# A change to a kernel

A Trainium2 kernel in Tile. Each change is traced through the code before it is run; then its result is given, and at the end why.

## The inputs

From the reference program:

~~~python
D_MODEL = 1024
BATCH = 1
SEQ = 1024
DEPTH = 1
GRID_W = 64
HEAD_DIM = 64
N_HEADS_DIL = 8
N_HEADS_NA = 8
WIDTH_DIL = N_HEADS_DIL * HEAD_DIM
WIDTH_NA = N_HEADS_NA * HEAD_DIM
DIL_PATTERNS = ((128, 1), (512, 4), (2048, 16))
QUERY_BLOCK = 64
NA_ROWS_MAX = 8
NA_COLS = 16
T5_BUCKETS = 32
T5_MAX_DISTANCE = 1024
D_FF = 2816
CONV_WIDTH = 3
RMS_EPS = 1e-6
IN_SPLITS = (WIDTH_DIL, WIDTH_DIL, WIDTH_DIL, WIDTH_NA, WIDTH_NA, WIDTH_NA, D_MODEL, D_MODEL)
IN_COLS = sum(IN_SPLITS)
kernel_name = "hybrid_dilated_neighbourhood_gated_encoder"
_drawn_inputs = setup_inputs
def setup_inputs(seed: int = 0) -> dict:
    key = jax.random.key(seed)
    ks = jax.random.split(key, 20)
    f32 = jnp.float32
    nrm = lambda k, shape, s: (jax.random.normal(k, shape, f32) * s)
    return {
        "x": nrm(ks[0], (BATCH, SEQ, D_MODEL), 1.0),
        "c": nrm(ks[1], (BATCH, D_MODEL), 1.0),
        "w_ada": nrm(ks[2], (DEPTH, D_MODEL, 6 * D_MODEL), D_MODEL ** -0.5),
        "b_ada": nrm(ks[3], (DEPTH, 6 * D_MODEL), 0.02),
        "g_mix": 1.0 + nrm(ks[4], (DEPTH, D_MODEL), 0.02),
        "w_in": nrm(ks[5], (DEPTH, D_MODEL, IN_COLS), D_MODEL ** -0.5),
        "rel_bias": nrm(ks[6], (T5_BUCKETS, N_HEADS_DIL), 0.5),
        "na_rpb": nrm(ks[7], (DEPTH, N_HEADS_NA, 2 * NA_ROWS_MAX - 1, 2 * NA_COLS - 1), 0.5),
        "w_branch_dil": nrm(ks[8], (DEPTH, WIDTH_DIL, D_MODEL), WIDTH_DIL ** -0.5),
        "w_branch_na": nrm(ks[9], (DEPTH, WIDTH_NA, D_MODEL), WIDTH_NA ** -0.5),
        "w_out": nrm(ks[10], (DEPTH, D_MODEL, D_MODEL), D_MODEL ** -0.5),
        "g_ffn": 1.0 + nrm(ks[11], (DEPTH, D_MODEL), 0.02),
        "w_up": nrm(ks[12], (DEPTH, D_MODEL, 2 * D_FF), D_MODEL ** -0.5),
        "conv_w": nrm(ks[13], (DEPTH, CONV_WIDTH, 2 * D_FF), CONV_WIDTH ** -0.5),
        "conv_b": nrm(ks[14], (DEPTH, 2 * D_FF), 0.01),
        "w_down": nrm(ks[15], (DEPTH, D_FF, D_MODEL), D_FF ** -0.5),
        "g_final": 1.0 + nrm(ks[16], (D_MODEL,), 0.02),
    }
def setup_inputs(seed=0):
    import zlib
    import numpy as np
    out = dict(_drawn_inputs(seed))
    spreads = {}
    factors = {'g_mix': 8.0, 'g_ffn': 4.053, 'conv_b': 21.502, 'g_final': 8.289}
    for name, (base, spread) in spreads.items():
        noise = np.random.default_rng([zlib.crc32(name.encode()), seed]).standard_normal(out[name].shape)
        drawn = base * np.exp(spread * noise) if base else spread * noise
        out[name] = __import__('jax').numpy.asarray(drawn.astype(out[name].dtype))
    for name, factor in factors.items():
        out[name] = (out[name] * factor).astype(out[name].dtype)
    return out
~~~

## The kernel

This version passes the check below. Parts that the changes do not touch are left out, as marked.

~~~python
import contextlib
import math
import numpy as np
import concourse.bass as bass
from concourse import mybir
FT = mybir.dt.float32
FR = mybir.dt.float32r
AF = mybir.ActivationFunctionType
OP = mybir.AluOpType
PSUM = bass.MemoryType.PSUM
DRAM = bass.MemoryType.DRAM
S = 1024
D = 1024
KT = 8
FF = 22
EPS = 1e-6
NEG = -1e30
BIG = 3.0e38
G = 3
NA_T0 = (0, 2, 6, 10)
NA_NC = (6, 8, 8, 6)
def hybrid_encoder(tc, xT, c, w_ada, small, w_in, p1_bias, p23_bias, na_bias, ln2_mult, ident, w_br, w_out,
                   w_up, w_down, out):
    nc = tc.nc
    act, dve, pool, pe, sp = nc.scalar, nc.vector, nc.gpsimd, nc.tensor, nc.sync
    const = tc.alloc_tile_pool(name="const", bufs=1)
    wpool = tc.alloc_tile_pool(name="w", bufs=2)
    dram = tc.alloc_tile_pool(name="scr", bufs=1, space=DRAM)
    def f(ap):
        return ap.bitcast(FT)
    idt = const.tile([128, 128], FT, name="idt")
    sp.dma_start(idt, ident)
    sm = const.tile([128, 248], FT, name="sm")
    cs = const.tile([128, KT], FT, name="cs")
    sp.dma_start(cs, c)
    ones = const.tile([128, 1], FT, name="ones")
    dve.memset(ones, 1.0)
    ada = const.tile([128, 48], FT, name="ada")
    am1 = const.tile([128, KT], FT, name="am1")
    am2 = const.tile([128, KT], FT, name="am2")
    b_ada, g_mix, g_ffn, g_fin = sm[:, 0:48], sm[:, 48:56], sm[:, 56:64], sm[:, 64:72]
    conv = sm[:, 72:248].rearrange("p (j m) -> p j m", j=4)
    def split(raw, hi, lo, lo_eng):
        act.activation(hi, raw, AF.Copy)
        lo_eng.tensor_tensor(lo, raw, f(hi), OP.subtract)
    def w_load(src):
        raw = wpool.tile([128, KT, 128], FT, name="wraw")
        sp.dma_start(raw, src)
        return raw
    def w_split(raw, lo_eng):
        hi = wpool.tile([128, KT, 128], FR, name="whi")
        lo = wpool.tile([128, KT, 128], FR, name="wlo")
        split(raw, hi, lo, lo_eng)
        return hi, lo
    def weights(src, lo_eng):
        return w_split(w_load(src), lo_eng)
    def product(psum, w, moving, k0=0, n=KT, ks=None):
        whi, wlo = w
        for k in ks or range(n):
            mhi, mlo = moving(k)
            pe.matmul(psum, whi[:, k0 + k], mhi, start=k == 0, stop=False)
            pe.matmul(psum, whi[:, k0 + k], mlo, start=False, stop=False)
            pe.matmul(psum, wlo[:, k0 + k], mhi, start=False, stop=k == n - 1)
    halves = [slice(0, 512), slice(512, 1024)]
    hpool = tc.alloc_tile_pool(name="h", bufs=1, side="right")
    h = {}
    ps_g = tc.alloc_tile_pool(name="psg", bufs=2, space=PSUM)
    qkpool = tc.alloc_tile_pool(name="qk", bufs=3)
    def add_sums(pcol, sq, first):
        for t in range(4):
            pe.matmul(pcol[:, t:t + 1], sq[:, t * 128:(t + 1) * 128], ones, start=first and t == 0, stop=not first and t == 3,
                      skip_group_check=True)
    def rstd_of(pcol, n):
        r = wpool.tile([128, KT], FT, name="rs", bufs=2)
        dve.tensor_scalar(r[:, :n], pcol[:, :n], 1.0 / D, EPS, OP.mult, OP.add)
        act.activation(r[:, :n], r[:, :n], AF.Sqrt)
        dve.reciprocal(r[:, :n], r[:, :n])
        return r
    def bcast(r, psum_pool, tag, n=4):
        pb = psum_pool.tile([128, 512], FT, name="pbc", tag=tag)
        for t in range(n):
            pe.transpose(pb[:, t * 128:(t + 1) * 128], r[:, t:t + 1].to_broadcast([128, 128]), idt)
        return pb
    def h_tile(dtype=FR):
        return hpool.tile([128, 512], dtype, name="h", bufs=32)
    def ada_load(j):
        wt = []
        for t in range(KT):
            wt.append(work.tile([128, 512], FT, name="wada", bufs=14))
            sp.dma_start(wt[t], w_ada[j][:, t])
        return wt
    def ada_sums(parts):
        pa = ps_s.tile([128, 4], FT, name="pada", bufs=1)
        for i, (w, col) in enumerate(parts):
            for m in range(4):
                pe.matmul(pa[:, m:m + 1], w[:, m * 128:(m + 1) * 128], col, start=i + m == 0,
                          stop=i == len(parts) - 1 and m == 3, skip_group_check=True)
        return pa
    def ada_bias(j, pa):
        dve.tensor_tensor(ada[:, 4 * j:4 * j + 4], pa, b_ada[:, 4 * j:4 * j + 4], OP.add)
    def ada_rows(wt, ts, acc=None):
        for t in ts:
            if acc is None:
                acc = wt[t]
                dve.tensor_scalar(acc, acc, cs[:, t:t + 1], None, OP.mult)
            else:
                dve.scalar_tensor_tensor(acc, wt[t], cs[:, t:t + 1], acc, OP.mult, OP.add)
    def ada_rows_pool(wt, ts=range(3), acc=None):
        for t in ts:
            act.activation(wt[t], wt[t], AF.Copy, scale=cs[:, t:t + 1])
            if acc is None:
                acc = t
            else:
                pool.tensor_tensor(wt[acc], wt[acc], wt[t], OP.add)
    def ada_join(wt, a=3, b=0):
        dve.tensor_tensor(wt[a], wt[a], wt[b], OP.add)
    def ada_chunk(j, wt):
        ada_rows(wt, range(KT))
        ada_bias(j, ada_sums([(wt[0], ones)]))
    def x_load(hf):
        x = []
        for k in range(KT):
            x.append(work.tile([128, 512], FT, name="xl", bufs=1) if hf + k == KT else h_tile(FT))
            sp.dma_start(x[k], xT[k][:, halves[hf]])
        return x
    def squares(x, eng):
        accs = [work.tile([128, 512], FT, name="sq", bufs=2) for _ in range(2)]
        for k in range(KT):
            acc = accs[k // 4]
            sq = work.tile([128, 512], FT, name="mt", bufs=4) if k % 4 else acc
            act.activation(sq, x[k], AF.Square)
            if k % 4:
                eng[k // 4].tensor_tensor(acc, acc, sq, OP.add)
        pcol = ps_s.tile([128, KT], FT, name="pcol")
        add_sums(pcol, accs[0], True)
        add_sums(pcol, accs[1], False)
        return pcol
    def norm_bcast(pcol):
        return bcast(rstd_of(pcol, 4), ps_s, "pbc")
    def to_sbuf(pb):
        bc = work.tile([128, 512], FT, name="mt", bufs=4)
        act.activation(bc, pb, AF.Copy)
        return bc
    def scale_x(x, pb, bc, ks, e):
        for k in ks:
            e.tensor_tensor(x[k], x[k], pb if e is dve else bc, OP.mult)
    def modulate(x, hf, ks, lo_eng):
        for k in ks:
            a, b = am1[:, k:k + 1], ada[:, k:k + 1]
            hi, lo = h[hf, k] = h_tile(), h_tile()
            act.activation(hi, x[k], AF.Identity, bias=b, scale=a)
            t = work.tile([128, 512], FT, name="mt", bufs=4)
            dve.tensor_scalar(t, x[k], a, b, OP.mult, OP.add)
            lo_eng[k % 2].tensor_tensor(lo, t, f(hi), OP.subtract)
    def v_load(br, hv):
        return [w_load(w_in[(8, 20)[br] + 2 * hv + t]) for t in range(2)]
    def v_split(raws, lo_eng):
        hi = work.tile([128, KT, 256], FR, name="vwh")
        lo = work.tile([128, KT, 256], FR, name="vwl")
        for t in range(2):
            cc = slice(t * 128, t * 128 + 128)
            split(raws[t], hi[:, :, cc], lo[:, :, cc], lo_eng)
        return hi, lo
    va_s = dram.tile([S, 512], FT, name="vas")
    va_b = dram.tile([9, 128, 512], FT, name="vab")
    vb_c = dram.tile([S, 512], FT, name="vbc")
    vb_s = [dram.tile([64 * n, 512], FT, name=f"vb{cb}") for cb, n in enumerate(NA_NC)]
    g_scr = dram.tile([16, 128, S], FT, name="gs")
    o_scr = [dram.tile([4, 128, S], FT, name=n) for n in ("oa", "ob")]
    def v_product(st, w, p=None, ks=range(KT)):
        hi, lo = w
        p = ps_s.tile([128, 256], FT, name="pv", bufs=3) if p is None else p
        sc = slice(st % 4 * 128, st % 4 * 128 + 128)
        for k in ks:
            hhi, hlo = (t[:, sc] for t in h[st // 4, k])
            pe.matmul(p, hhi, hi[:, k], start=k == 0, stop=False)
            pe.matmul(p, hhi, lo[:, k], start=False, stop=False)
            pe.matmul(p, hlo, hi[:, k], start=False, stop=k == KT - 1)
        return p
    def v_out(br, hv, st, p):
        vs = work.tile([128, 256], FT, name="vs", bufs=3)
        act.activation(vs, p, AF.Copy)
        sp.dma_start((va_s, vb_c)[br][st * 128:st * 128 + 128, hv * 256:hv * 256 + 256], vs)
    work = tc.alloc_tile_pool(name="start", bufs=2, reuse_waits="tile")
    ps_s = tc.alloc_tile_pool(name="psst", bufs=1, space=PSUM, reuse_waits="tile")
    sig = work.tile([128, KT], FT, name="sig", bufs=1)
    act.activation(sig, cs, AF.Sigmoid)
    dve.tensor_tensor(cs, cs, sig, OP.mult)
    def am1_part(j):
        ks = slice(4 * j, 4 * j + 4)
        dve.scalar_tensor_tensor(am1[:, ks], ada[:, 8 + 4 * j:12 + 4 * j], 1.0, g_mix[:, ks], OP.add, OP.mult)
    with tc.manual_schedule(engines={e.engine for e in (sp, act, dve, pool, pe)}):
        x = [x_load(0)]
        sp.dma_start(sm, small)
        ada_w = {j: ada_load(j) for j in (2, 0)}
        qk_raw = [w_load(w_in[0]), w_load(w_in[4])]
        ada_w.update({j: ada_load(j) for j in (3, 1)})
        pcol = squares(x[0], (dve, dve))
        ada_rows(ada_w[2], range(2))
        pb = norm_bcast(pcol)
        ada_rows_pool(ada_w[2], range(2, 4))
        bc = to_sbuf(pb)
        ada_rows_pool(ada_w[2], (4,), 2)
        scale_x(x[0], pb, bc, range(4, 6), pool)
        ada_rows(ada_w[2], range(5, 7), ada_w[2][0])
        ada_join(ada_w[2], 0, 2)
        pa = ada_sums([(ada_w[2][7], cs[:, 7:8]), (ada_w[2][0], ones)])
        ada_rows_pool(ada_w[0])
        scale_x(x[0], pb, bc, range(6, 7), pool)
        scale_x(x[0], pb, bc, range(2), dve)
        ada_rows(ada_w[0], range(3, 6))
        ada_bias(2, pa)
        am1_part(0)
        ada_rows(ada_w[0], (6,), ada_w[0][3])
        ada_join(ada_w[0])
        ada_rows(ada_w[0], (7,), ada_w[0][3])
        pa = ada_sums([(ada_w[0][3], ones)])
        scale_x(x[0], pb, bc, range(2, 4), dve)
        qk_w = [w_split(raw, e) for raw, e in zip(qk_raw, (dve, pool))]
        ada_bias(0, pa)
        modulate(x[0], 0, range(4), (dve, dve))
        qk_psum = [ps_g.tile([128, 512], FT, name="pj") for _ in range(2)]
        for k in range(4):
            for p, w in zip(qk_psum, qk_w):
                product(p, w, lambda k: h[0, k], ks=[k])
        ada_rows_pool(ada_w[3])
        ada_rows(ada_w[3], range(3, 7))
        ada_join(ada_w[3])
        pa = ada_sums([(ada_w[3][7], cs[:, 7:8]), (ada_w[3][3], ones)])
        ada_rows_pool(ada_w[1])
        scale_x(x[0], pb, bc, range(7, 8), pool)
        ada_rows(ada_w[1], range(3, 7))
        v_raw = v_load(0, 0)
        x.append(x_load(1))
        v_w = v_split(v_raw, pool)
        ada_bias(3, pa)
        ada_join(ada_w[1])
        ada_rows(ada_w[1], (7,), ada_w[1][3])
        am1_part(1)
        pa = ada_sums([(ada_w[1][3], ones)])
        ada_bias(1, pa)
        modulate(x[0], 0, range(4, 8), (dve, dve))
        for k in range(4, 8):
            for p, w in zip(qk_psum, qk_w):
                product(p, w, lambda k: h[0, k], ks=[k])
        pvs = [v_product(0, v_w)]
        pcol = squares(x[1], (dve, pool))
        pvs.append(v_product(1, v_w, ks=range(4)))
        pb = norm_bcast(pcol)
        v_out(0, 0, 0, pvs[0])
        v_product(1, v_w, pvs[1], range(4, 8))
        bc = to_sbuf(pb)
        scale_x(x[1], pb, bc, range(0, 8, 2), dve)
        scale_x(x[1], pb, bc, range(1, 8, 2), pool)
        v_out(0, 0, 1, pvs[1])
        pvs += [v_product(st, v_w) for st in (2, 3)]
        modulate(x[1], 1, range(4), (dve, pool))
        for st in (2, 3):
            v_out(0, 0, st, pvs[st])
        modulate(x[1], 1, range(4, 8), (dve, pool))
        v_w = [v_w, v_split(v_load(0, 1), pool)]
        for j in (4, 5):
            ada_chunk(j, ada_load(j))
    def qk_tiles(br, pr, ws=None, ps=None):
        qt, kt = ((0, 4), (12, 16))[br]
        qs = [qkpool.tile([128, S], FR, name="qs") for _ in range(2)]
        ks = [qkpool.tile([128, S], FR, name="ks") for _ in range(2)]
        kl = qkpool.tile([128, S], FR, name="kl", bufs=2)
        qb = []
        def q_half(hf, w, p=None):
            cols = halves[hf]
            if p is None:
                p = ps_g.tile([128, 512], FT, name="pj")
                product(p, w, lambda k: h[hf, k])
            for i in range(2):
                a, b = slice(64 * i, 64 * i + 64), slice(64 - 64 * i, 128 - 64 * i)
                if br == 0:
                    parts = [(qs[i][:, cols], p)]
                else:
                    qv = qs[i].rearrange("p (c w r t) -> p r w c t", c=4, w=16, r=4)
                    pv = p.rearrange("p (r w c t) -> p r w c t", r=2, w=16, c=4)
                    parts = [(qv[:, cols.start // 256 + r], pv[:, r]) for r in range(2)]
                for d, pp in parts:
                    act.activation(d[a], pp[a], AF.Copy)
                    dve.tensor_tensor(d[b], pp[a], f(d[a]), OP.subtract)
        def q_blocks():
            for i in range(2):
                q = qkpool.tile([128, S], FR, name="qb", bufs=2)
                for r in range(4):
                    pool.tensor_scalar(q.rearrange("p (b r j) -> p r b j", b=8, r=4)[:, r],
                                       f(qs[i][:, 256 * r:256 * r + 256]).rearrange("p (b j) -> p b j", b=8), 1.0, None,
                                       OP.mult)
                qb.append(q)
        def k_half(hf, w, p=None):
            cols = halves[hf]
            if p is None:
                p = ps_g.tile([128, 512], FT, name="pj")
                product(p, w, lambda k: h[hf, k])
            for i in range(2):
                a, b = slice(64 * i, 64 * i + 64), slice(64 - 64 * i, 128 - 64 * i)
                act.activation(ks[i][a, cols], p[a], AF.Copy, scale=0.125)
                act.activation(ks[i][b, cols], p[a], AF.Copy, scale=0.125)
                dve.scalar_tensor_tensor(kl[a, cols], p[a], 0.125, f(ks[i][a, cols]), OP.mult, OP.subtract)
        if ws:
            for hf in range(2):
                q_half(hf, ws[0], None if hf else ps[0])
                k_half(hf, ws[1], None if hf else ps[1])
            q_blocks()
        else:
            w = weights(w_in[qt + pr], pool)
            for hf in range(2):
                q_half(hf, w)
            if br == 0:
                q_blocks()
            w = weights(w_in[kt + pr], pool)
            for hf in range(2):
                k_half(hf, w)
        return qs, ks, kl, qb
    def va_load(head, work):
        cc = slice(64 * head, 64 * head + 64)
        vr = work.tile([128, 17, 64], FT, name="vr", bufs=1)
        sp.dma_start(vr[:, 0:8], va_s.rearrange("(t p) n -> p t n", p=128)[:, :, cc])
        sp.dma_start(vr[:, 8:15], va_b[1:8].rearrange("j p n -> p j n")[:, :, cc])
        for x_, j in ((15, 0), (16, 8)):
            sp.dma_start(vr[0:64, x_], va_b[j, 0:64, cc])
        return vr
    def va_chunks(cc):
        v4 = va_s.rearrange("(r t) n -> r t n", r=4)[:, :, cc]
        for r in range(4):
            sp.dma_start(va_b[1:8, 32 * r:32 * r + 32, cc], v4[r, 16:240].rearrange("(j p) n -> j p n", p=32))
        for j, t0 in ((0, 0), (8, 240)):
            sp.dma_start(va_b[j, 0:64, cc].rearrange("(r p) n -> r p n", r=4), v4[:, t0:t0 + 16])
    def vb_load(head, work):
        cc = slice(64 * head, 64 * head + 64)
        vr = work.tile([128, 17, 64], FT, name="vr", bufs=1)
        for cb in range(4):
            n = NA_NC[cb]
            sp.dma_start(vr[:16 * n, 4 * cb:4 * cb + 4], vb_s[cb].rearrange("(g p) n -> p g n", g=4)[:, :, cc])
        return vr
    def vb_chunks(cc):
        for cb in range(4):
            t0, n = NA_T0[cb], NA_NC[cb]
            for r in range(4):
                sp.dma_start(vb_s[cb].rearrange("(w r t) n -> r w t n", r=4, t=n)[r, :, :, cc],
                             vb_c[256 * r:256 * r + 256, cc].rearrange("(w t) n -> w t n", t=16)[:, t0:t0 + n])
    qk = qk_tiles(0, 0, qk_w, qk_psum)
    for br in range(2):
        for hv in range(2):
            w = v_split(v_load(br, hv), pool) if br else v_w[hv]
            for st in range(8):
                if br + hv or st > 3:
                    v_out(br, hv, st, v_product(st, w))
            (va_chunks, vb_chunks)[br](slice(hv * 256, hv * 256 + 256))
            for j in range(2):
                jj = 4 + 4 * br + 2 * hv + j
                if jj > 5:
                    ada_chunk(jj, ada_load(jj))
    dve.scalar_tensor_tensor(am2, ada[:, 32:40], 1.0, g_ffn, OP.add, OP.mult)
    work.release()
    ps_s.release()
    ps_a = tc.alloc_tile_pool(name="psa", bufs=2, space=PSUM, reuse_waits="tile")
    def finish_o(po, dst):
        act.activation(dst, po[64:128], AF.Copy)
        dve.tensor_tensor(dst, po[0:64], dst, OP.add)
    def block_chunks(b):
        lo, hi = 32 * b - 16, 32 * b + 16
        if b == 0:
            return ((16, 48), (0, 16)), 192, 192
        if b == 7:
            return ((240, 256), (208, 240)), 0, 192
        return ((lo, hi), (hi, hi + 32)), 64, 256
    def attend_dil(pr, qk, work):
        qs, ks, kl, qb = qk
        u = [work.tile([128, S], FT, name=n) for n in ("u1", "u23")]
        st = work.tile([128, 2, 4, 8], FT, name="st")
        for i in range(2):
            head = 2 * pr + i
            a = slice(64 * i, 64 * i + 64)
            k4 = ks[i].rearrange("p (r t) -> p r t", r=4)
            l4 = kl.rearrange("p (r t) -> p r t", r=4)
            bt = work.tile([128, 768], FT, name="bias", bufs=2)
            sp.dma_start(bt[:, 0:384], p1_bias[head])
            sp.dma_start(bt[:, 384:768], p23_bias[head])
            pool.tensor_tensor(bt[:, 384:768], bt[:, 384:768], lnm, OP.add)
            vr = va_load(head, work)
            vv = work.tile([128, 17, 128], FR, name="vv")
            for m, cs_ in ((128, slice(0, 15)), (64, slice(15, 17))):
                act.activation(vv[:m, cs_, 0:64], vr[:m, cs_], AF.Copy)
                pool.tensor_tensor(vv[:m, cs_, 64:128], vr[:m, cs_], f(vv[:m, cs_, 0:64]), OP.subtract)
            def softmax(d, bias, pp, mi, li):
                dve.tensor_tensor_reduce(pp, d, bias, -1.0, BIG, OP.add, OP.min, mi)
                act.activation(pp, pp, AF.Exp, bias=mi, scale=-1.0, accum_out=li)
            def split_t(pt, m=128, c0=0, c1=512, tt=None):
                th, tl = tt or (work.tile([128, 512], FR, name="th", bufs=3), work.tile([128, 512], FR, name="tl", bufs=3))
                act.activation(th[:m, c0:c1], pt[:m, c0:c1], AF.Copy)
                dve.tensor_tensor(tl[:m, c0:c1], pt[:m, c0:c1], f(th[:m, c0:c1]), OP.subtract)
                return th, tl
            for r in range(4):
                s = ps_a.tile([128, 512], FT, name="S")
                P = work.tile([128, 2, 256], FT, name="P", bufs=5)
                for g in range(2):
                    d = s[:, 256 * g:256 * g + 256]
                    qc = slice(256 * r + 128 * g, 256 * r + 128 * g + 128)
                    kc = slice(256 * r, 256 * r + 256)
                    pe.matmul(d, qs[i][:, qc], ks[i][:, kc], start=True, stop=False)
                    pe.matmul(d, qs[i][a, qc], kl[a, kc], start=False, stop=True)
                    e = 2 * r + g
                    softmax(d, bt[:, 512 - 128 * g:768 - 128 * g], P[:, g], st[:, i, 2, e:e + 1], st[:, i, 3, e:e + 1])
                pt = ps_a.tile([128, 512], FT, name="T")
                for kc in range(2):
                    for g in range(2):
                        pe.transpose(pt[:, 256 * kc + 128 * g:256 * kc + 128 * g + 128],
                                     P[:, g, 128 * kc:128 * kc + 128], idt)
                tt = split_t(pt)
                if r % 2 == 0:
                    po = ps_a.tile([128, 512], FT, name="O")
                for kc in range(2):
                    for x_, t in enumerate(tt):
                        pe.matmul(po[:, 256 * (r % 2):256 * (r % 2) + 256], vv[:, 2 * r + kc],
                                  t[:, 256 * kc:256 * kc + 256], start=kc == 0 and x_ == 0, stop=kc == 1 and x_ == 1)
                if r % 2:
                    dst = u[1][a, 256 * r - 256:256 * r + 256]
                    finish_o(po, dst)
            at = {}
            po = [None, None]
            for n, bs in enumerate(((0, 7), (1, 2), (3, 4), (5, 6))):
                s = ps_a.tile([128, 512], FT, name="S")
                P = work.tile([128, 2, 256], FT, name="P", bufs=5)
                for x_, b in enumerate(bs):
                    chunks, off, w = block_chunks(b)
                    d = s[:, 256 * x_:256 * x_ + w]
                    qc = slice(128 * b, 128 * b + 128)
                    if w == 256:
                        (t0, _), (_, t1) = chunks
                        keys = [(d, slice(t0, t1), 32)]
                    else:
                        keys = [(d[:, c:c + 4 * (t1 - t0)], slice(t0, t1), t1 - t0)
                                for c, (t0, t1) in zip((0, 4 * (chunks[0][1] - chunks[0][0])), chunks)]
                    for dd, ts, t in keys:
                        pe.matmul(dd, qb[i][:, qc], k4[:, :, ts].rearrange("p r (c t) -> p c r t", t=t), start=True,
                                  stop=False)
                        pe.matmul(dd, qb[i][a, qc], l4[a, :, ts].rearrange("p r (c t) -> p c r t", t=t), start=False,
                                  stop=True)
                    softmax(d, bt[:, off:off + w], P[:, x_, :w], st[:, i, 0, b:b + 1], st[:, i, 1, b:b + 1])
                    at[b] = P[:, x_]
                if n == 0:
                    continue
                grp = ((0, 8, 1), (2, 3), (4, 5), (6, 7))[n - 1] if n < 3 else (4, 5, 6, 7)
                for js in ([grp] if n < 3 else [(4, 5), (6, 7)]):
                    pt = ps_a.tile([128, 512], FT, name="T")
                    c0, where = 0, {}
                    for j in js:
                        where[j] = c0
                        for b in (j - 1, j):
                            if 0 <= b < 8:
                                m = 64 if j in (0, 8) else 128
                                o = {(0, 0): 128, (0, 1): 0, (7, 7): 64, (7, 8): 0}.get((b, j), 128 * (j - b))
                                pe.transpose(pt[:m, c0:c0 + 128], at[b][:, o:o + m], idt)
# ... lines 459 to 464 left out
                    for j in js:
# ... lines 466 to 468 left out
                        for part in parts:
                            z = part[0] // 4
                            fresh = po[z] is None
                            if fresh:
                                po[z] = ps_a.tile([128, 512], FT, name="O")
# ... lines 474 to 482 left out
        xs = work.tile([128, 2, 2, 8], FT, name="xs")
        for r in range(4):
            for q in range(4):
                dve.tensor_copy(xs[32 * r:32 * r + 32, :, :, q:8:4], st[32 * q:32 * q + 32, :, 2:4, 2 * r:2 * r + 2])
        fa = work.tile([128, 2, 2, 8], FT, name="fa")
        fb = work.tile([128, 2, 2, 8], FT, name="fb")
        fl = work.tile([128, 2, 8], FT, name="fl")
        dve.tensor_tensor(fl, st[:, :, 0], xs[:, :, 0], OP.min)
        dve.tensor_tensor(fa[:, 0], fl, st[:, :, 0], OP.subtract)
        dve.tensor_tensor(fa[:, 1], fl, xs[:, :, 0], OP.subtract)
        act.activation(fa, fa, AF.Exp)
        dve.tensor_tensor(fb[:, 0], fa[:, 0], st[:, :, 1], OP.mult)
        dve.tensor_tensor(fb[:, 1], fa[:, 1], xs[:, :, 1], OP.mult)
        dve.tensor_tensor(fl, fb[:, 0], fb[:, 1], OP.add)
# ... lines 497 to 499 left out
        fx = work.tile([128, 2, 8], FT, name="fx")
# ... lines 501 to 503 left out
        for g, fac in ((0, fa[:, 0]), (1, fx)):
            for z in range(2):
                fw = work.tile([128, 4, 2, 64], FT, name="P", bufs=5)
                act.activation(fw, fac[:, :, 4 * z:4 * z + 4].rearrange("p i b -> p b i")
                               .rearrange("p b (i o) -> p b i o", o=1).to_broadcast([128, 4, 2, 64]), AF.Copy)
                pt = ps_a.tile([128, 512], FT, name="T")
# ... lines 510 to 518 left out
    def attend_na(pr, qk, work):
        qs, ks, kl, qb = qk
        oT = work.tile([128, S], FT, name="u1")
        for i in range(2):
            head = 2 * pr + i
            a = slice(64 * i, 64 * i + 64)
            kv, lv = (t.rearrange("p (r w t) -> p w r t", r=4, w=16) for t in (ks[i], kl))
            st = work.tile([128, 2, 8], FT, name="stb")
            vr = vb_load(head, work)
            vv = work.tile([128, 17, 128], FR, name="vv")
# ... lines 529 to 533 left out
            for cb in range(4):
                t0, n = NA_T0[cb], NA_NC[cb]
                kn = 48 * n
                bt = work.tile([128, 768], FT, name="bias", bufs=2)
                sp.dma_start(bt[:, :2 * kn], na_bias[head][:, col:col + 2 * kn])
                P = work.tile([128, 2, 384], FT, name="P", bufs=5)
                for R in range(2):
                    s = ps_a.tile([128, 512], FT, name="S")
# ... lines 542 to 548 left out
                    dve.tensor_tensor_reduce(pp, d, bt[:, kn * R:kn * R + kn], -1.0, BIG, OP.add, OP.min,
                                             st[:, 0, e:e + 1])
                    act.activation(pp, pp, AF.Exp, bias=st[:, 0, e:e + 1], scale=-1.0, accum_out=st[:, 1, e:e + 1])
                col += 2 * kn
                dve.reciprocal(st[:, 1, 2 * cb:2 * cb + 2], st[:, 1, 2 * cb:2 * cb + 2])
                for R in range(2):
                    pp = P[:, R, :kn]
                    (pool, dve)[R].tensor_scalar(pp, pp, st[:, 1, 2 * cb + R:2 * cb + R + 1], None, OP.mult)
                pn[cb] = P
            for pair in ((0, 3), (1, 2)):
                m = 16 * NA_NC[pair[0]]
                t3 = []
                spots = [[(cb, 0, 0), (cb, 1, 0), (cb, 1, 1), (cb, 3, 1)] for cb in pair]
                spots.append([(pair[0], 2, 0), (pair[0], 2, 1), (pair[1], 2, 0), (pair[1], 2, 1)])
                for sp4 in spots:
                    pt = ps_a.tile([128, 512], FT, name="T")
                    for x_, (cb, g, R) in enumerate(sp4):
                        pe.transpose(pt[:m, 128 * x_:128 * x_ + 128], pn[cb][:, R, m * (g - R):m * (g - R) + m], idt)
                    th = work.tile([128, 512], FR, name="th", bufs=3)
                    tl = work.tile([128, 512], FR, name="tl", bufs=3)
                    act.activation(th[:m], pt[:m], AF.Copy)
                    dve.tensor_tensor(tl[:m], pt[:m], f(th[:m]), OP.subtract)
                    t3.append((th, tl))
                po = ps_a.tile([128, 512], FT, name="O")
                for y, cb in enumerate(pair):
# ... lines 574 to 586 left out
    def gate_tile(t, work):
        w = weights(w_in[24 + t], pool)
        for hf, cols in enumerate(halves):
            p = ps_g.tile([128, 512], FT, name="pj")
            product(p, w, lambda k: h[hf, k])
            g = work.tile([128, 512], FT, name="gs")
            act.activation(g, p, AF.Copy)
            sp.dma_start(g_scr[t][:, cols], g)
    with tc.tile_pool(name="at", bufs=2, reuse_waits="tile") as work:
        lnm = work.tile([128, 384], FT, name="lnm", bufs=1)
# ... lines 597 to 607 left out
    ps = tc.alloc_tile_pool(name="ps", bufs=1, space=PSUM, reuse_waits="tile")
    mxpool = tc.alloc_tile_pool(name="mx", bufs=1, side="right", reuse_waits="tile")
    def half_tile(dtype=FT):
        return mxpool.tile([128, 512], dtype, name="x2", bufs=16)
    def load_x(src, hf, m):
        x = half_tile()
        sp.dma_start(x, src[m][:, halves[hf]])
        return x
    x2 = [[load_x(xT, hf, m) for m in range(KT)] for hf in range(2)]
    mpool = tc.alloc_tile_pool(name="mg", bufs=1, side="right", reuse_waits="tile")
    ms = [mpool.tile([128, KT, S], FR, name=n) for n in ("mhi", "mlo")]
    def o_operands(br, tp):
        o = [tp.tile([128, 4, S], FR, name=f"o{br}{n}") for n in ("hi", "lo")]
        for hf in range(2):
            for pr in range(4):
                raw = opool.tile([128, 512], FT, name="oraw", bufs=4)
                sp.dma_start(raw, o_scr[br][pr][:, halves[hf]])
                split(raw, o[0][:, pr, halves[hf]], o[1][:, pr, halves[hf]], dve)
        return o
    opool = tc.alloc_tile_pool(name="o", bufs=1, reuse_waits="tile")
    o = [o_operands(0, opool)]
    with tc.tile_pool(name="gate", bufs=1, reuse_waits="tile") as work:
        o.append(o_operands(1, work))
        for m in range(KT):
            w = weights(w_br[m], pool)
            for hf in range(2):
                sg = []
                for br in range(2):
                    g = work.tile([128, 512], FT, name="g", bufs=4)
                    sp.dma_start(g, g_scr[8 * br + m][:, halves[hf]])
                    act.activation(g, g, AF.Sigmoid)
                    p = ps.tile([128, 512], FT, name="pj", bufs=6)
                    product(p, w, lambda k: [t[:, k, halves[hf]] for t in o[br]], 4 * br, 4)
                    dve.tensor_tensor(g, p, g, OP.mult)
                    sg.append(g)
                dve.tensor_tensor(sg[0], sg[0], sg[1], OP.add)
                split(sg[0], ms[0][:, m, halves[hf]], ms[1][:, m, halves[hf]], dve)
    opool.release()
    def operand(t, hi, lo, lo_eng):
        act.activation(hi, t, AF.Copy)
        lo_eng.tensor_tensor(lo, t, f(hi), OP.subtract)
    STEPS = (("11", "B11"), ("S2", "T2"), ("S1", "T1"), ("S3", "T3"), ("12", "B21"), ("S4", "B22"), ("22", "T4"))
    names = tuple(b for _, b in STEPS)
    def a_operands(raw, n, work, st):
# ... lines 652 to 654 left out
        def pair(src, names, hi, lo):
            split(src, hi, lo, pool)
            for i, name in enumerate(names):
                st[name] = (hi[:, i], lo[:, i])
        pool.tensor_tensor(S1, a21, a22, OP.add)
        pool.tensor_tensor(S2, S1, a11, OP.subtract)
        pool.tensor_tensor(a21, a11, a21, OP.subtract)
        hi, lo = (wpool.tile([128, KT, 128], FR, name=t).rearrange("p (a b) m -> p a b m", a=2)[:, :, :n]
# ... lines 663 to 665 left out
        hi, lo = (work.tile([128, 2, n, 128], FR, name=t, bufs=3) for t in ("wsh", "wsl"))
# ... lines 667 to 669 left out
        hi, lo = (work.tile([128, 2, n, 128], FR, name=t, bufs=3) for t in ("wsh", "wsl"))
# ... lines 671 to 675 left out
    def products(st, n, moving, done, seq=range(7)):
        p, c = {}, {}
        def bank(x_):
            p[x_] = ps.tile([128, 512], FT, name="pj", bufs=6)
            return p[x_]
        def tmp(x_):
            c[x_] = wide()
            return c[x_]
        for j in seq:
            a, b = STEPS[j]
            x_ = "abcdacd"[j]
            psum = bank(x_) if j < 4 else p[x_]
            whi, wlo = st[a]
            for k in range(n):
                bhi, blo = moving(b, k)
# ... lines 691 to 713 left out
    def reserve(tile_pool, tags):
        for name, size, bufs in tags:
            tile_pool.tile([128, size // 4], FT, name=name, bufs=bufs)
    keep = tc.alloc_tile_pool(name="keep", bufs=1, reuse_waits="tile")
    reserve(keep, (("wc", 2048, 5), ("big", 4096, 9)))
    def wide(dtype=FT):
        return keep.tile([128, 512], dtype, name="wc", bufs=5)
    def big(shape, dtype=FT):
        return keep.tile(shape, dtype, name="big", bufs=9)
    movs = {g0: {} for g0 in range(0, 9, G)}
    rest = (9, 10, 20, 21)
    def moved(n, src):
        hi, lo = ((work2 if n in ("B11", "T2", "T1", "T3") else work1).tile(
            [128, 512], FR, name=n + e, bufs=G) for e in "hl")
        operand(src, hi, lo, dve)
        return hi, lo
    def a_load(i):
        ra = big([128, S])
        sp.dma_start(ra, a_scr[i])
        return ra
    def b_operands(g0, mov):
# ... lines 735 to 743 left out
        for n, src in (("B11", 0), ("T2", 1), ("T1", None), ("T3", 0), ("B21", 2), ("B22", 3), ("T4", 2)):
            mov[n] = []
            for k in range(G):
# ... lines 747 to 749 left out
                if n == "T4":
                    dve.tensor_tensor(b21, b21, t2, OP.subtract)
                mov[n].append(moved(n, t1[k] if n == "T1" else b[k][src]))
            yield
    def end_operands(ends):
        ra = [a_load(i) for i in rest]
        yield
        yield
        spots = [(hf, i) for hf in range(2) for i in range(4)]
        for j in range(7):
            for x_, (hf, i) in enumerate(spots):
                if x_ // G == j:
                    ends[hf, i] = moved(names[j], ra[i][:, halves[hf]])
            yield
    def acc(m, hf, src):
        xx = x3[m, hf]
        dve.scalar_tensor_tensor(xx, src, ada[:, 40 + m:41 + m], xx, OP.mult, OP.add)
    jobs = [(g0, q) for g0 in range(0, 9, G) for q in range(4)]
    def down_load(g0, q):
        raw = []
        for i in range(2):
            r = wpool.tile([128, KT, 128], FT, name="wraw").rearrange("p (a b) m -> p a b m", a=2)[:, :, :G]
            sp.dma_start(r, w_down[q + 4 * i].rearrange("p (a b) m -> p a b m", a=2)[:, :, g0:g0 + G])
            raw.append(r)
        return raw
    oppool = tc.alloc_tile_pool(name="ops", bufs=1, reuse_waits="tile")
    ops = {n: [oppool.tile([128, 4, 512], FR, name=n + e) for e in ("hi", "lo")] for n in ("B21", "B11")}
    x_scr = dram.tile([KT, 128, S], FT, name="xs")
    a_scr = dram.tile([FF, 128, S], FT, name="as")
# ... lines 779 to 781 left out
    def shifted(src, b, hi, lo):
        act.activation(hi, src, AF.Identity, bias=b)
        dve.scalar_tensor_tensor(lo, src, b, f(hi), OP.add, OP.subtract)
    def out_tile(hf, m, sqa, scaled):
        cols = halves[hf]
        w = weights(w_out[m], dve)
        p = ps.tile([128, 512], FT, name="pj", bufs=6)
# ... lines 789 to 798 left out
    def up_load(t):
        raw = []
        for i in range(2):
            r = big([128, KT, 128]) if t % 2 else wpool.tile([128, KT, 128], FT, name="wraw")
            sp.dma_start(r, w_up[t + FF * i])
            raw.append(r.rearrange("p (a b) m -> p a b m", a=2))
        return raw
    raw = [big([128, 2, 512]) for _ in range(4)]
# ... lines 807 to 810 left out
    pcol = ps.tile([128, KT], FT, name="pcol")
    add_sums(pcol, sqa, True)
    add_sums(pcol, sq, False)
    bc = bcast(rstd_of(pcol, 4), ps, "pbc")
    for k in range(KT):
        dve.tensor_tensor(m1[k], m1[k], bc, OP.mult)
        hi, lo = ops[("B11", "B21")[k // 4]]
        shifted(m1[k], shift2[:, k:k + 1], hi[:, k % 4], lo[:, k % 4])
    m2 = []
    sqa = wide()
    for m in range(KT - 1):
        m2.append(half_tile())
        out_tile(1, m, sqa, m2[m])
    sts = [{} for _ in range(FF)]
    late_mm = contextlib.ExitStack()
    late_mm.enter_context(tc.manual_schedule(engines={pe.engine}))
    m2.append(half_tile())
    sq = out_tile(1, KT - 1, sqa, m2[KT - 1])
    mpool.release()
    oppool2 = tc.alloc_tile_pool(name="ops2", bufs=1, side="right", reuse_waits="tile")
    for n in ("T2", "T1", "T3"):
        ops[n] = [oppool2.tile([128, 4, 512], FR, name=n + e) for e in ("hi", "lo")]
    late = {n: [] for n in ("B22", "T4")}
    with tc.tile_pool(name="up", bufs=2, reuse_waits="tile") as work:
        def conv_in(y, t, hf, src):
            act.activation(y[:, halves[hf]], src, AF.Identity, bias=conv[:, 3, t:t + 1], scale=conv[:, 1, t:t + 1])
        def conv_taps(y, t, ph):
            w0, w2 = conv[:, 0, t:t + 1], conv[:, 2, t:t + 1]
            def tap(dst, src, wt):
                dve.scalar_tensor_tensor(y[:, dst], src, wt, y[:, dst], OP.mult, OP.add)
            tap(slice(256, 768), ph[0], w0)
            tap(slice(768, 1024), ph[1][:, 0:256], w0)
            tap(slice(1, 256), ph[1][:, 256:511], w0)
            tap(slice(0, 256), ph[0][:, 256:512], w2)
            tap(slice(256, 768), ph[1], w2)
            tap(slice(768, 1023), ph[0][:, 1:256], w2)
        def up_products(t, st, seq=range(7)):
            u, ys = [{}, {}], {i: big([128, S]) for i in range(2) if t == FF - 1}
            def done(i, hf, src):
# ... lines 850 to 858 left out
                if len(u[0]) + len(u[1]) == 4:
                    act.activation(ys[1], ys[1], AF.Gelu_apprx_tanh)
                    dve.tensor_tensor(ys[0], ys[0], ys[1], OP.mult)
                    sp.dma_start(a_scr[t], ys[0])
            return products(st, 4, lambda n, k: late[n][k] if n in late else (ops[n][0][:, k], ops[n][1][:, k]), done,
                            seq)
        raw = {t: up_load(t) for t in range(2)}
# ... lines 866 to 872 left out
        def advance(g):
            for j in g:
                if j >= 0:
                    return j
        pcol = ps.tile([128, KT], FT, name="pcol")
        add_sums(pcol, sqa, True)
        next(gens[0])
        add_sums(pcol, sq, False)
        advance(gens[0])
        bc = bcast(rstd_of(pcol, 4), ps, "pbc")
        advance(gens[1])
        advance(gens[0])
# ... lines 885 to 887 left out
        def t_scale(k):
            for i in (k, 4 + k):
                dve.tensor_tensor(m2[i], m2[i], bc, OP.mult)
        def t_diffs(k):
            dve.tensor_tensor(m1[k], m2[k], m1[k], OP.subtract)
            dve.tensor_tensor(t2[k], m2[4 + k], m1[k], OP.subtract)
        def t_split(n, k, src, b):
            shifted(src, b, ops[n][0][:, k], ops[n][1][:, k])
        with tc.manual_schedule(engines={act.engine, dve.engine, pool.engine}):
# ... lines 897 to 908 left out
            for k in range(4):
                late["B22"].append((half_tile(FR), half_tile(FR)))
                shifted(m2[4 + k], shift2[:, 4 + k:5 + k], *late["B22"][k])
            for k in range(4):
                late["T4"].append((half_tile(FR), half_tile(FR)))
                operand(m1[4 + k], *late["T4"][k], pool)
        for g in gens:
            advance(g)
        late_mm.close()
        for t in range(FF):
# ... lines 919 to 926 left out
            for j in gens[t] if t < 2 else up_products(t, sts[t]):
# ... lines 928 to 934 left out
                if t == FF - 1 and j == 3:
                    oppool2.release()
                    work2 = tc.alloc_tile_pool(name="down2", bufs=1, side="right", reuse_waits="tile")
# ... lines 938 to 946 left out
    work1 = tc.alloc_tile_pool(name="down", bufs=1, reuse_waits="tile")
# ... lines 948 to 966 left out
    for hf in range(2):
        cols = halves[hf]
        for m in range(KT):
            raw = wpool.tile([128, KT, 128], FT, name="wraw")
            sp.dma_start(raw[:, :4].rearrange("p (a b) m -> p a b m", a=2),
                         w_down[m].rearrange("p (a b) m -> p a b m", a=2)[:, :, 9:11])
            whi = wpool.tile([128, KT, 128], FR, name="whi")
            wlo = wpool.tile([128, KT, 128], FR, name="wlo")
            split(raw[:, :4], whi[:, :4], wlo[:, :4], dve)
            p = ps.tile([128, 512], FT, name="pj", bufs=6)
# ... lines 977 to 988 left out
        pcol = ps.tile([128, KT], FT, name="pcol")
        add_sums(pcol, sqa, True)
        add_sums(pcol, sq, False)
        bc = bcast(rstd_of(pcol, 4), ps, "pbc")
        for m in range(KT):
            xx = x3[m, hf]
            dve.scalar_tensor_tensor(xx, xx, g_fin[:, m:m + 1], bc, OP.mult, OP.mult)
            sp.dma_start(out[m][:, cols], xx)
    for p in (work2, mxpool, work1, keep, ps, dram, wpool, const):
        p.release()
_POS = np.array([4 * t + r for r in range(4) for t in range(256)])
def _bucket(rel):
    n, exact = 16, 8
    a = np.abs(rel)
    af = np.maximum(a, 1).astype(np.float32)
    large = exact + (np.log(af / np.float32(exact)) / np.float32(math.log(1024 / exact))
                     * np.float32(n - exact)).astype(np.int32)
    large = np.minimum(large, n - 1)
    return np.where(rel > 0, n, 0) + np.where(a < exact, a, large)
def _p1_index():
    p = np.arange(128)[:, None]
    def window(u0, u1):
        r, u = np.divmod(np.arange(4 * (u1 - u0)), u1 - u0)
        rel = 4 * (u0 + u - 16 - p % 32) + r - p // 32
        return np.where(np.abs(rel) <= 64, _bucket(rel), 32)
    return np.concatenate([window(32, 48), window(0, 32), window(32, 64), window(16, 32)], axis=1)
def _p23_index():
    p, u = np.arange(128)[:, None], np.arange(384)[None, :]
    dt = u - 128 - p
    near, far = np.abs(dt) <= 64, dt % 4 == 0
    return np.where(near | far, _bucket(4 * dt), 32), np.where(near & far, math.log(2.0), 0.0).astype(np.float32)
def _na_index():
    parts = []
    p = np.arange(128)[:, None]
    for cb in range(4):
        n = NA_NC[cb]
        for R in range(2):
# ... lines 1026 to 1030 left out
            idx = np.clip(kr - qr + 7, 0, 14) * 31 + np.clip(kc - qc, -15, 15) + 15
            parts.append(np.where(ok, idx, 15 * 31))
    return np.concatenate(parts, axis=1)
def _rows(w):
    k, n = w.shape[0] // 128, w.shape[1] // 128
    return w.reshape(k, 128, n, 128).transpose(2, 1, 0, 3)
def _cols(v):
    return v.reshape(-1, 128).T
# ... lines 1039 to 1061 left out
def kernel(**inputs):
# ... lines 1063 to 1068 left out
    args = {k: nc.dram_tensor(k, v.shape, mybir.dt.from_np(v.dtype), kind="ExternalInput").ap()
            for k, v in arrays.items()}
    out = nc.dram_tensor("out", (KT, 128, S), FT, kind="ExternalOutput").ap()
# ... lines 1072 to 1079 left out
~~~

## The check

Each version is built for the chip and then run in the instruction-level simulator with its race detector on. The run must end, and the outputs must be finite and agree with the reference within bounds. A version can fail by a data race, a semaphore race, a deadlock, NaN or inf, wrong values, a read of memory that it has not written, or a refusal by the build. The simulator fills memory that was never written with NaN and refuses most reads of bytes that still belong to an earlier tile. Tile gives a tile its slot at its first write; tiles of one tag take their slots in the order in which the code first writes them, while other ready work may be reordered; a deadlock over slots is found when the kernel is built.

## Change 1, to the kernel above

~~~diff
--- before.py
+++ after.py
@@ -199,14 +199,13 @@
         ada_rows(ada_w[2], range(2))
         pb = norm_bcast(pcol)
         ada_rows_pool(ada_w[2], range(2, 4))
+        ada_rows(ada_w[2], range(4, 7), ada_w[2][0])
         bc = to_sbuf(pb)
-        ada_rows_pool(ada_w[2], (4,), 2)
-        scale_x(x[0], pb, bc, range(4, 6), pool)
-        ada_rows(ada_w[2], range(5, 7), ada_w[2][0])
+        scale_x(x[0], pb, bc, range(4, 5), pool)
         ada_join(ada_w[2], 0, 2)
         pa = ada_sums([(ada_w[2][7], cs[:, 7:8]), (ada_w[2][0], ones)])
         ada_rows_pool(ada_w[0])
-        scale_x(x[0], pb, bc, range(6, 7), pool)
+        scale_x(x[0], pb, bc, range(5, 7), pool)
         scale_x(x[0], pb, bc, range(2), dve)
         ada_rows(ada_w[0], range(3, 6))
         ada_bias(2, pa)
@@ -216,7 +215,7 @@
         ada_rows(ada_w[0], (7,), ada_w[0][3])
         pa = ada_sums([(ada_w[0][3], ones)])
         scale_x(x[0], pb, bc, range(2, 4), dve)
-        qk_w = [w_split(raw, e) for raw, e in zip(qk_raw, (dve, pool))]
+        qk_w = [w_split(raw, pool) for raw in qk_raw]
         ada_bias(0, pa)
         modulate(x[0], 0, range(4), (dve, dve))
         qk_psum = [ps_g.tile([128, 512], FT, name="pj") for _ in range(2)]
@@ -232,7 +231,7 @@
         ada_rows(ada_w[1], range(3, 7))
         v_raw = v_load(0, 0)
         x.append(x_load(1))
-        v_w = v_split(v_raw, pool)
+        v_w = [v_split(v_raw, pool)]
         ada_bias(3, pa)
         ada_join(ada_w[1])
         ada_rows(ada_w[1], (7,), ada_w[1][3])
@@ -243,24 +242,26 @@
         for k in range(4, 8):
             for p, w in zip(qk_psum, qk_w):
                 product(p, w, lambda k: h[0, k], ks=[k])
-        pvs = [v_product(0, v_w)]
-        pcol = squares(x[1], (dve, pool))
-        pvs.append(v_product(1, v_w, ks=range(4)))
+        v_raw = v_load(0, 1)
+        ada_w[4] = ada_load(4)
+        pvs = [v_product(0, v_w[0])]
+        pcol = squares(x[1], (dve, dve))
+        pvs.append(v_product(1, v_w[0], ks=range(4)))
         pb = norm_bcast(pcol)
         v_out(0, 0, 0, pvs[0])
-        v_product(1, v_w, pvs[1], range(4, 8))
+        v_product(1, v_w[0], pvs[1], range(4, 8))
         bc = to_sbuf(pb)
         scale_x(x[1], pb, bc, range(0, 8, 2), dve)
         scale_x(x[1], pb, bc, range(1, 8, 2), pool)
         v_out(0, 0, 1, pvs[1])
-        pvs += [v_product(st, v_w) for st in (2, 3)]
+        pvs += [v_product(st, v_w[0]) for st in (2, 3)]
         modulate(x[1], 1, range(4), (dve, pool))
         for st in (2, 3):
             v_out(0, 0, st, pvs[st])
         modulate(x[1], 1, range(4, 8), (dve, pool))
-        v_w = [v_w, v_split(v_load(0, 1), pool)]
-        for j in (4, 5):
-            ada_chunk(j, ada_load(j))
+        v_w.append(v_split(v_raw, pool))
+        ada_chunk(4, ada_w[4])
+        ada_chunk(5, ada_load(5))
     def qk_tiles(br, pr, ws=None, ps=None):
         qt, kt = ((0, 4), (12, 16))[br]
         qs = [qkpool.tile([128, S], FR, name="qs") for _ in range(2)]
~~~

### Trace

**Step 1, the diff in order.**
- Hunk 1: for `ada_w[2]`, row 4 leaves ACT/Pool and joins rows 5 and 6 in one DVE call placed before `to_sbuf`. The Pool calls of `scale_x` on `x[0]` become 4 and then 5..6. Tags `wada`, `mt`, `h`.
- Hunk 2: both `w_split` calls for `qk_raw` subtract on Pool. Tags `whi`, `wlo`, `wraw`.
- Hunk 3: `v_w` becomes a list with one pair.
- Hunk 4: `v_load(0, 1)` and `ada_load(4)` move up on SP, ahead of the `v_out` stores. `squares(x[1], …)` takes `(dve, dve)`. `v_product` takes `v_w[0]`. The tail appends the second `v_split` and calls `ada_chunk(4, ada_w[4])` and `ada_chunk(5, ada_load(5))`. Tags `wraw`, `wada`, `sq`, `mt`, `vwh`, `vwl`.

**Step 2, is every row of `ada_w[2]` summed exactly once?** `ada_rows(ada_w[2], range(2))` has `acc` None at t=0, so row 0 is scaled in place, then row 1 is added. `ada_rows_pool(ada_w[2], range(2, 4))` scales rows 2 and 3 on ACT, and Pool adds row 3 into row 2. `ada_rows(ada_w[2], range(4, 7), ada_w[2][0])` enters the else branch at t=4, 5, 6, each as `dve.scalar_tensor_tensor(acc, wt[t], cs[:, t:t + 1], acc, …)`. `ada_join(ada_w[2], 0, 2)` adds row 2 into row 0. Row 7 goes into `ada_sums` with `cs[:, 7:8]`. Rows 0 to 7 each count once with one factor of `cs`; row 4 is no longer scaled by ACT, so it is not scaled twice. Only the order of the fp32 additions differs.

**Step 3, is each `x[0][k]` scaled once, before its modulate?** Pool takes `range(4, 5)`, `range(5, 7)` and the unchanged `range(7, 8)`; DVE takes `range(2)` and `range(2, 4)`. That is 4, 5, 6, 7, 0, 1, 2, 3. `modulate(x[0], 0, range(4), …)` follows the DVE calls, and `modulate(x[0], 0, range(4, 8), …)` follows the Pool call for 7. `bc` is written by `to_sbuf` before the first Pool read, and with `e` equal to `pool` the expression `pb if e is dve else bc` keeps Pool on SBUF. The Trainium skill's PSUM page says that GpSimd cannot touch PSUM; no new Pool operand is there.

**Step 4, can the new DVE rows block the start of SP's queue?** `wada` has 14 slots. `ada_load(2)` takes 8 and `ada_load(0)` takes 6, so its seventh and eighth tiles wait for releases. If slots rotate, these are rows 0 and 1 of `ada_w[2]`. Row 1 ends with DVE's second instruction of `ada_rows(ada_w[2], range(2))`. Row 0 ends with PE's `ada_sums`, which needs rows 0 to 7, `cs` and `ones`. Rows 4, 5 and 6 were loaded by SP ahead of `ada_load(0)`. DVE's earlier work is squares sums, rows 0..1 and `rstd_of`; none needs `qk_raw` or a later load. Pool before the join does the row 2/3 addition and `scale_x` 4. Hence SP moves on. With slots taken from any free one, row 1 or 3 comes free sooner. No cycle.

**Step 5, the following `wada` loads.** `ada_load(3)` holds tiles 17..24, whose rotating predecessors are tiles 3..10: `ada_w[2][2..7]` and `ada_w[0][0..1]`. Their last readers are the joins and `ada_sums`, earlier in DVE and PE order. `ada_load(1)` holds tiles 25..32, with predecessors 11..18: `ada_w[0][2..7]` and `ada_w[3][0..1]`. `ada_w[3][0]` ends with `ada_join(ada_w[3])` on DVE, behind `modulate` of 0..3 and behind Pool's `ada_rows_pool(ada_w[3])`, now queued behind two qk subtractions. Those need `qk_raw`, which SP issued before `ada_load(3)`. Every wait points back.

**Step 6, hunk 2: operands and `wraw`.** `pool.tensor_tensor(lo, raw, f(hi), OP.subtract)` has three SBUF operands, legal for GpSimd, and `hi` is written by ACT just before. `whi` and `wlo` have two slots each for two weights. DVE loses one subtraction; its next work, `ada_bias(0, pa)` and `modulate`, does not read `lo`. PE's `product` reads `wlo` after Pool, an order that Tile tracks through the tile.

**Step 7, the `mt` tag around `bc`.** The squares of `x[0]` use six tiles and `bc` is the seventh, of 4 slots. In `modulate` 0..3 four `t` tiles follow; the fourth (tile 11) could want the slot of `bc`, read last by `scale_x(… range(7, 8), pool)`, later in the code. Could DVE now wait on Pool in a circle? Pool before that call does two qk subtractions, then the additions of `ada_w[3]` rows 0..2 and `ada_w[1]` rows 0..2. These need ACT scaling, which sits after the four `hi` activations, and those read only `x[0]`, `am1` and `ada`. `ada_w[1][0..2]` are tiles 25..27, behind tiles 11..13, released by ACT, DVE and PE work on `ada_w[0]` that precedes `modulate`. Pool therefore reaches scale 7 without DVE's fourth `t`. No circle either way.

**Step 8, the moved `v_load(0, 1)`.** `wraw` has 2 slots: qk tiles 1, 2; `v_load(0, 0)` tiles 3, 4; now tiles 5, 6. These wait for the first `v_split` (ACT and Pool), which comes earlier in the code. Its inputs are tiles 3 and 4, earlier on SP. Python rebinds `v_raw` only after `v_w = [v_split(v_raw, pool)]` has consumed the first pair. The second pair is read by `v_w.append(v_split(v_raw, pool))`; no other `wraw` tile is asked for in between. `vwh` and `vwl` have 2 slots for two live pairs.

**Step 9, the moved `ada_load(4)` ahead of the stores.** Tiles 33..40 have predecessors 19..26: `ada_w[3][2..7]`, `ada_w[1][0..1]`. Their last readers are the two last `ada_sums` and joins, earlier than the load. None waits on a `v_out`. `vs` has 3 slots, so ACT's fourth `v_out` waits for SP's first store, and SP gets there past `v_load(0, 1)` and `ada_load(4)`, whose waits point to earlier ACT, Pool, DVE and PE work. `ada_load(5)`, tiles 41..48, finds six free slots and then those that `ada_chunk(4, …)` releases, written before it. `ada_chunk` itself scales rows 0..7 and adds the bias once.

**Step 10, `squares` on DVE alone.** `acc` k=0 and k=4 take two `sq` slots; the six `mt` tiles are consumed by DVE in ACT's order, so 4 slots suffice. `accs[1]` still precedes the second `add_sums`.

**Step 11, names after the block.** `w = v_split(…) if br else v_w[hv]` needs a two-element list of pairs; it gets `v_w[0]` and the appended one. All `v_product` calls inside pass `v_w[0]`. Tags, sizes and PSUM tiles are unchanged, so space does not grow.

**Step 12, weighing.** The left-out lines lie outside this block. No value is dropped or doubled, and no wait points forward into a circle. The riskiest access is SP's early `ada_load(4)` and `v_load(0, 1)` before the stores; `pa = ada_sums([(ada_w[1][3], ones)])` and the first `v_split`, both written earlier, close it. The forecast is a pass.

Verdict before the run: it passes the check (chance of passing: 94 in 100).

### Result

The version passed the check.

## Why change 1 passed

A near version deadlocked:

~~~text
DeadlockException: Deadlock detected!
Tile wada_477 (needed by I-478, InstDMACopy from kernel.py::90) is waiting for a slot of tag 'wada' (without tag= or offset=, a tile's tag is its name) of pool 'start' (bufs=14); all of that tag's slots are held by wada_449, wada_451, wada_453, wada_455, wada_457, wada_459, wada_461, wada_463, wada_465, wada_467, wada_469, wada_471, wada_473, wada_475.
Tile wraw_1219 (needed by I-1220, InstDMACopy from kernel.py::48) is waiting for a slot of tag 'wraw' (without tag= or offset=, a tile's tag is its name) of pool 'w' (bufs=2); all of that tag's slots are held by wraw_445, wraw_447.
[cut]
~~~

From that version to this one:

~~~diff
--- before.py
+++ after.py
@@ -244,5 +244,5 @@
                 product(p, w, lambda k: h[0, k], ks=[k])
         v_raw = v_load(0, 1)
-        ada_w = {j: ada_load(j) for j in (4, 5)}
+        ada_w[4] = ada_load(4)
         pvs = [v_product(0, v_w[0])]
         pcol = squares(x[1], (dve, dve))
@@ -261,6 +261,6 @@
         modulate(x[1], 1, range(4, 8), (dve, pool))
         v_w.append(v_split(v_raw, pool))
-        for j in (4, 5):
-            ada_chunk(j, ada_w[j])
+        ada_chunk(4, ada_w[4])
+        ada_chunk(5, ada_load(5))
     def qk_tiles(br, pr, ws=None, ps=None):
         qt, kt = ((0, 4), (12, 16))[br]
~~~

The riskiest place is `ada_w[4] = ada_load(4)`, now ahead of the `v_out` stores on SP. Its 8 `wada` tiles fit the 14 slots: the slots they need come free through work written before the load, so SP reaches the stores. The next load stands in `ada_chunk(5, ada_load(5))`, after `ada_chunk(4, ada_w[4])`.

The near version loaded 4 and 5 together: 16 tiles for 14 slots. Its message lists 14 holders, `wada_449` to `wada_475`: in order of creation, eight tiles of `ada_load(4)` and six of `ada_load(5)`. `wada_477` is the seventh of `ada_load(5)`.

The first work to release such a slot is `ada_chunk` of 4, and on DVE that stands behind `modulate(x[1], 1, range(4, 8), (dve, pool))`, which needs `hi` from ACT. ACT stands at its fourth `v_out`, since `vs` has `bufs=3` and the stores are queued on SP behind the blocked load. The message is cut before naming `vs`, so that link is likely. `wraw_1219` waits behind `wraw_445` and `wraw_447`, likely the `v_load(0, 1)` pair, which the same ACT queue has yet to split.

The deciding rule, that a load on an in-order queue must not wait for a slot whose release depends on later work of that queue, follows from the code and the message.

On a chip. No chip run of this version is shown, and a pass in the simulator leaves that open.

The trace in hindsight. Step 9 decided it: SP passes `ada_load(4)` before the stores that `vs` needs, and `ada_load(5)` waits only for `ada_chunk(4, …)`.

False step 5: "Their last readers are the joins and `ada_sums`". That fits three of the eight; `ada_w[2][4..6]` end in DVE `ada_rows`, and `ada_w[2][3]` and `ada_w[0][1]` in Pool additions.

False step 7: "released by ACT, DVE and PE work": tile 11, `ada_w[0][2]`, is released by a Pool addition.

False step 9: "the two last `ada_sums` and joins": `ada_w[3][2]` and `ada_w[1][1]` end on Pool, `ada_w[3][4..6]` in `ada_rows`.

False step 12: `ada_sums([(ada_w[1][3], ones)])` does not close it; that is tile 28, outside predecessors 19..26.

The readers named for step 9 are all written before `ada_load(4)`. Those named for steps 5 and 7 are written after the loads of 3 and 1, so "Every wait points back" in step 5 is false in code order; it does no harm, since they need nothing that SP issues behind the waiting tile. No step rested on left-out lines.

To carry over. When loads are moved ahead of stores on one in-order queue, count their tiles against the tag's slots, and check that each slot they need is released by work that does not wait for those stores.
